# Giving the tensor engine a quarter of the mid-pass expert value sums, with deeper row rings, a two-slot weight ring and sample scores moved to PSUM bank 5

A Trainium2 kernel in raw Bass, reviewed for correctness before it was run.

## The reference

~~~python
import math
import jax, jax.numpy as jnp
from jax import lax
import numpy as np
D_MODEL = 1024
BATCH = 1
SEQ = 512
DEPTH = 2
DEC_BATCH = 8
DEC_SEQ = 8
PAST_LEN = 4096
PAGE_SIZE = 128
N_MEM = 256
D_CONV = D_MODEL
CONV_W = 3
D_SG = D_MODEL
SG_GROUPS = 8
SG_GROUP_DIM = D_SG // SG_GROUPS
CHUNK = 128
X_HEADS = 4
X_HEAD_DIM = D_MODEL // X_HEADS
N_KEYS = 128
N_EXPERTS = N_KEYS * N_KEYS
PEER_HEADS = 8
PEER_TOPK = 16
PEER_QDIM = 256
PEER_HALF = PEER_QDIM // 2
PEER_BLOCK = 128
EPS = 1e-6
N_IN = 3 * D_CONV + 2 * D_SG + 2 * D_MODEL
SPLITS = (D_CONV, 2 * D_CONV, 3 * D_CONV, 3 * D_CONV + D_SG, 3 * D_CONV + 2 * D_SG,
          3 * D_CONV + 2 * D_SG + D_MODEL)
kernel_name = 'hybrid_conv_sgu_peer_decoder_step'
def _rmsnorm(x, g):
    xf = x.astype(jnp.float32)
    y = xf * lax.rsqrt(jnp.mean(xf * xf, axis=-1, keepdims=True) + EPS)
    return (y * g).astype(x.dtype)
def _layernorm(x, g, b):
    xf = x.astype(jnp.float32)
    mu = jnp.mean(xf, axis=-1, keepdims=True)
    var = jnp.mean(jnp.square(xf - mu), axis=-1, keepdims=True)
    return ((xf - mu) * lax.rsqrt(var + EPS) * g + b).astype(x.dtype)
def _spatial_gate(vn, sg_w, sg_b):
    bn, L, _ = vn.shape
    c = min(CHUNK, L)
    n = L // c
    vr = vn.reshape(bn, n, c, SG_GROUPS, SG_GROUP_DIM)
    mask = jnp.tril(jnp.ones((c, c), dtype=bool))
    w = jnp.where(mask, sg_w[:, :c, :c], 0).astype(vn.dtype)
    mixed = jnp.einsum('gts,bnsgd->bntgd', w, vr) + sg_b[:, :c].T[:, :, None].astype(vn.dtype)
    return mixed.reshape(bn, L, D_SG)
def _mixer(h, conv_buf, p):
    proj = jnp.einsum('bld,dn->bln', h, p['w_in'])
    b_g, c_g, h_a, u, v, g_a, g_b = jnp.split(proj, SPLITS, axis=-1)
    z = c_g * h_a
    L = z.shape[1]
    zp = jnp.concatenate([conv_buf.astype(z.dtype), z], axis=1)
    conv = sum(p['conv_w'][j] * zp[:, j:j + L] for j in range(CONV_W))
    new_buf = zp[:, L:]
    o_a = jnp.einsum('blc,cd->bld', b_g * conv, p['w_a_out'])
    u = jax.nn.gelu(u)
    vn = _layernorm(jax.nn.gelu(v), p['sg_ln_g'], p['sg_ln_b'])
    s = _spatial_gate(vn, p['sg_w'], p['sg_b'])
    o_b = jnp.einsum('blc,cd->bld', u * s, p['w_b_out'])
    m = jax.nn.sigmoid(g_a) * o_a + jax.nn.sigmoid(g_b) * o_b
    return jnp.einsum('bld,de->ble', m, p['w_mix_o']), new_buf, vn
def _mem_kv(mem, g_mem, w_k, w_v):
    m = _rmsnorm(mem, g_mem)
    bn = mem.shape[0]
    k = jnp.einsum('bmd,de->bme', m, w_k).reshape(bn, N_MEM, X_HEADS, X_HEAD_DIM)
    v = jnp.einsum('bmd,de->bme', m, w_v).reshape(bn, N_MEM, X_HEADS, X_HEAD_DIM)
    return k, v
def _cross_attn(h, mem_k, mem_v, w_q, w_o):
    bn, L, _ = h.shape
    q = jnp.einsum('bld,de->ble', h, w_q).reshape(bn, L, X_HEADS, X_HEAD_DIM)
    s = jnp.einsum('blhe,bmhe->bhlm', q, mem_k.astype(q.dtype)).astype(jnp.float32) / math.sqrt(X_HEAD_DIM)
    pr = jax.nn.softmax(s, axis=-1).astype(h.dtype)
    o = jnp.einsum('bhlm,bmhe->blhe', pr, mem_v.astype(h.dtype)).reshape(bn, L, D_MODEL)
    return jnp.einsum('bld,de->ble', o, w_o)
def _peer(h, w_pq, sub_keys, peer_u, peer_v):
    bn, L, D = h.shape
    t = h.reshape(-1, D)
    T = t.shape[0]
    q = jnp.einsum('td,de->te', t, w_pq).reshape(T, PEER_HEADS, 2, PEER_HALF)
    s = jnp.einsum('thpk,hpnk->thpn', q, sub_keys.astype(q.dtype)).astype(jnp.float32)
    s1, i1 = lax.top_k(s[:, :, 0], PEER_TOPK)
    s2, i2 = lax.top_k(s[:, :, 1], PEER_TOPK)
    cand = (s1[..., :, None] + s2[..., None, :]).reshape(T, PEER_HEADS, PEER_TOPK * PEER_TOPK)
    cidx = (i1[..., :, None] * N_KEYS + i2[..., None, :]).reshape(T, PEER_HEADS, PEER_TOPK * PEER_TOPK)
    top_s, pos = lax.top_k(cand, PEER_TOPK)
    idx = jnp.take_along_axis(cidx, pos, axis=-1).reshape(T, PEER_HEADS * PEER_TOPK)
    g = jax.nn.softmax(top_s, axis=-1).reshape(T, PEER_HEADS * PEER_TOPK).astype(t.dtype)
    pad = (-T) % PEER_BLOCK
    tp = jnp.pad(t, ((0, pad), (0, 0))).reshape(-1, PEER_BLOCK, D)
    ip = jnp.pad(idx, ((0, pad), (0, 0))).reshape(-1, PEER_BLOCK, PEER_HEADS * PEER_TOPK)
    gp = jnp.pad(g, ((0, pad), (0, 0))).reshape(-1, PEER_BLOCK, PEER_HEADS * PEER_TOPK)
    def block(args):
        tb, ib, gb = args
        ue = jnp.take(peer_u, ib, axis=0).astype(tb.dtype)
        a = jax.nn.gelu(jnp.einsum('td,ted->te', tb, ue))
        ve = jnp.take(peer_v, ib, axis=0).astype(tb.dtype)
        return jnp.einsum('te,ted->td', gb * a, ve)
    out = lax.map(block, (tp, ip, gp)).reshape(-1, D)[:T]
    return out.reshape(bn, L, D)
def _layer(x, conv_buf, mem_k, mem_v, p):
    mo, new_buf, vn = _mixer(_rmsnorm(x, p['g_mix']), conv_buf, p)
    x = x + mo
    x = x + _cross_attn(_rmsnorm(x, p['g_xattn']), mem_k, mem_v, p['w_xq'], p['w_xo'])
    x = x + _peer(_rmsnorm(x, p['g_ffn']), p['w_pq'], p['sub_keys'], p['peer_u'], p['peer_v'])
    return x, new_buf, vn
def setup_inputs(seed: int = 0) -> dict:
    key = jax.random.key(seed)
    ks = jax.random.split(key, 32)
    f32 = jnp.float32
    def nrm(k, shape, scale):
        return jax.random.normal(k, shape, f32) * scale
    def gain(k, shape):
        return 1.0 + 0.01 * jax.random.normal(k, shape, f32)
    return {
        'x_prompt': nrm(ks[0], (BATCH, SEQ, D_MODEL), 1.0),
        'x_sample': nrm(ks[1], (DEC_BATCH, DEC_SEQ, D_MODEL), 1.0),
        'state_conv': nrm(ks[2], (DEPTH, DEC_BATCH, CONV_W - 1, D_CONV), 0.5),
        'cache_mem_k': nrm(ks[3], (DEPTH, DEC_BATCH, N_MEM, X_HEADS, X_HEAD_DIM), 1.0),
        'cache_mem_v': nrm(ks[4], (DEPTH, DEC_BATCH, N_MEM, X_HEADS, X_HEAD_DIM), 1.0),
        'mem_prompt': nrm(ks[5], (BATCH, N_MEM, D_MODEL), 1.0),
        'g_mix': gain(ks[6], (DEPTH, D_MODEL)),
        'w_in': nrm(ks[7], (DEPTH, D_MODEL, N_IN), D_MODEL ** -0.5),
        'conv_w': nrm(ks[8], (DEPTH, CONV_W, D_CONV), CONV_W ** -0.5),
        'w_a_out': nrm(ks[9], (DEPTH, D_CONV, D_MODEL), D_CONV ** -0.5),
        'sg_ln_g': gain(ks[10], (DEPTH, D_SG)),
        'sg_ln_b': nrm(ks[11], (DEPTH, D_SG), 0.01),
        'sg_w': nrm(ks[12], (DEPTH, SG_GROUPS, CHUNK, CHUNK), CHUNK ** -0.5),
        'sg_b': 1.0 + nrm(ks[13], (DEPTH, SG_GROUPS, CHUNK), 0.01),
        'w_b_out': nrm(ks[14], (DEPTH, D_SG, D_MODEL), D_SG ** -0.5),
        'w_mix_o': nrm(ks[15], (DEPTH, D_MODEL, D_MODEL), D_MODEL ** -0.5),
        'g_xattn': gain(ks[16], (DEPTH, D_MODEL)),
        'g_mem': gain(ks[17], (DEPTH, D_MODEL)),
        'w_xq': nrm(ks[18], (DEPTH, D_MODEL, D_MODEL), D_MODEL ** -0.5),
        'w_xk': nrm(ks[19], (DEPTH, D_MODEL, D_MODEL), D_MODEL ** -0.5),
        'w_xv': nrm(ks[20], (DEPTH, D_MODEL, D_MODEL), D_MODEL ** -0.5),
        'w_xo': nrm(ks[21], (DEPTH, D_MODEL, D_MODEL), D_MODEL ** -0.5),
        'g_ffn': gain(ks[22], (DEPTH, D_MODEL)),
        'w_pq': nrm(ks[23], (DEPTH, D_MODEL, PEER_HEADS * PEER_QDIM), D_MODEL ** -0.5),
        'sub_keys': nrm(ks[24], (DEPTH, PEER_HEADS, 2, N_KEYS, PEER_HALF), PEER_HALF ** -0.5),
        'peer_u': nrm(ks[25], (DEPTH, N_EXPERTS, D_MODEL), D_MODEL ** -0.5),
        'peer_v': nrm(ks[26], (DEPTH, N_EXPERTS, D_MODEL), PEER_HEADS ** -0.5),
        'g_final': gain(ks[27], (D_MODEL,)),
    }
def reference(x_prompt, x_sample, state_conv, cache_mem_k, cache_mem_v, mem_prompt,
              g_mix, w_in, conv_w, w_a_out, sg_ln_g, sg_ln_b, sg_w, sg_b, w_b_out, w_mix_o,
              g_xattn, g_mem, w_xq, w_xk, w_xv, w_xo,
              g_ffn, w_pq, sub_keys, peer_u, peer_v, g_final):
    xp, xs = x_prompt, x_sample
    conv_p, mk_p, mv_p, conv_s, sgv_s = [], [], [], [], []
    for l in range(DEPTH):
        p = dict(g_mix=g_mix[l], w_in=w_in[l], conv_w=conv_w[l], w_a_out=w_a_out[l],
                 sg_ln_g=sg_ln_g[l], sg_ln_b=sg_ln_b[l], sg_w=sg_w[l], sg_b=sg_b[l],
                 w_b_out=w_b_out[l], w_mix_o=w_mix_o[l], g_xattn=g_xattn[l],
                 w_xq=w_xq[l], w_xo=w_xo[l], g_ffn=g_ffn[l], w_pq=w_pq[l],
                 sub_keys=sub_keys[l], peer_u=peer_u[l], peer_v=peer_v[l])
        mk, mv = _mem_kv(mem_prompt, g_mem[l], w_xk[l], w_xv[l])
        zero_buf = jnp.zeros((xp.shape[0], CONV_W - 1, D_CONV), xp.dtype)
        xp, nb_p, _ = _layer(xp, zero_buf, mk, mv, p)
        conv_p.append(nb_p)
        mk_p.append(mk)
        mv_p.append(mv)
        xs, nb_s, vn_s = _layer(xs, state_conv[l], cache_mem_k[l], cache_mem_v[l], p)
        conv_s.append(nb_s)
        sgv_s.append(vn_s)
    y_prompt = _rmsnorm(xp, g_final)
    y_sample = _rmsnorm(xs, g_final)
    new_state_conv_p = jnp.stack(conv_p)
    new_mem_k_p = jnp.stack(mk_p)
    new_mem_v_p = jnp.stack(mv_p)
    new_state_conv_s = jnp.stack(conv_s)
    new_sg_v_s = jnp.stack(sgv_s)
    return (y_prompt, y_sample, new_state_conv_p, new_mem_k_p, new_mem_v_p, new_state_conv_s, new_sg_v_s)
_drawn_inputs = setup_inputs
def setup_inputs(seed=0):
    import zlib
    import numpy as np
    out = dict(_drawn_inputs(seed))
    spreads = {}
    factors = {'sg_ln_g': 3.119,
     'sg_ln_b': 4.023,
     'sg_b': 2.93,
     'g_xattn': 3.632,
     'g_mem': 4.733,
     'g_final': 38.063,
     'g_ffn': 3.34}
    for name, (base, spread) in spreads.items():
        noise = np.random.default_rng([zlib.crc32(name.encode()), seed]).standard_normal(out[name].shape)
        drawn = base * np.exp(spread * noise) if base else spread * noise
        out[name] = __import__('jax').numpy.asarray(drawn.astype(out[name].dtype))
    for name, factor in factors.items():
        out[name] = (out[name] * factor).astype(out[name].dtype)
    return out
~~~

## The kernel before

This version passed the check below.

Parts that the change does not touch are left out, as marked.

~~~python
from contextlib import ExitStack
import concourse.bass as bass
from concourse import mybir
P = 128
DM = 1024
KC = DM // P
SEQ, NSEQ, NDEC = 512, 8, 8
NS = NSEQ * NDEC
GROUPS = [[(0, P), (1, P)], [(2, P), (3, P), (4, NS)]]
GC = 2 * P
NTILE = 5
DEPTH, CW = 2, 3
HEADS, HD, NMEM = 4, 256, 256
MC = NMEM // P
PH, NK, TOPK = 8, 128, 16
NE = NK * NK
NSEL = PH * TOPK
EPS = 1e-6
UW = 512
SLOTS = 3
BLK = 4
UF = KC * UW
GRP = 4
NU, NV = 6, 6
WRING = 4
NDIAG = 6
TSLOT = 4
FULL_SLOTS = 3
LAG = 8
FIRST = 40
HEAD = 40
WIDE = 64
CLOSE = 56
OVER = 3
TILE1 = 54
LATEST = 20
CARRIED = (-50, -41, -32, -23, -14, -5, 14, 38)
CARRY = 54
SEGS = 9
DIAG_EARLY = 3
MERGE_LATE = 12
TOKEN_KINDS = ("v", "mo", "k", "vv", "xo")
BESIDE = 5
LOWEST = -3.0e38
WIDE_ROWS, NARROW = 4, 4
FLAT = WIDE_ROWS * TOPK
NCAND = FLAT + (TOPK - WIDE_ROWS) * NARROW
F32 = mybir.dt.float32
U32 = mybir.dt.uint32
U16 = mybir.dt.uint16
I32 = mybir.dt.int32
ALU = mybir.AluOpType
ACT = mybir.ActivationFunctionType
AX = mybir.AxisListType.X
def ncols(g):
    return GC + (NS if g else 0)
def tile_picks(rows):
    return NSEL * rows // P
def pass_picks(p):
    return sum(tile_picks(rows) for t, rows in GROUPS[p % 2])
def pick_base(p):
    return sum(pass_picks(q) for q in range(p))
def step_base(p):
    return pick_base(p)
STEPS_IN_ALL = sum(pass_picks(p) for p in range(2 * DEPTH)) + LAG
def topk_window(p, i):
    if p == 2 * DEPTH - 1:
        return step_base(p) + (CARRY + 2 if i == 1 else NSEL * (i - 1) + OVER), step_base(p) + NSEL * i - (8 if i == 1 else LATEST)
    if p % 2:
        return step_base(p) + (0, TILE1)[i - 1], step_base(p) + (TILE1, 2 * HEAD)[i - 1]
    if p:
        return step_base(p) + OVER, step_base(p) + NSEL - LATEST
    return step_base(p) + FIRST, step_base(p) + FIRST + WIDE
def topk_parts(p, i):
    return (18, 15) if GROUPS[p % 2][i][1] == P else (13, 10)
def head_steps(p):
    return (FIRST + LAG, 2 * HEAD, 0, 0)[p]
def pass_of_pick(m):
    return max(p for p in range(2 * DEPTH) if pick_base(p) <= m)
def groups_by_step(at):
    return min(at, STEPS_IN_ALL - LAG) // GRP
def phase_jobs(p):
    g = p % 2
    nt = len(GROUPS[g])
    fm, last = 8 * ncols(g) * 4 / 2290, 7.1
    def tm(i, n):
# ... lines 87 to 97 left out
    def wide(i):
        return 2 if GROUPS[g][i][1] == P else 1
    jobs += [(("v", i), "act", wide(i), tm(i, nt)) for i in range(nt)]
    if not p:
# ... lines 102 to 105 left out
            jobs += [(("lg",), "dve", 2, 1), (("lb",), "dve", 2, 2 * nt)]
        jobs += block("h", a, "dve") + block("b", a, "dve") + block("u", a, "act")
    if g:
        jobs += [(("zo",), "act", 2, 1)]
    jobs += [(("mx", c), "dve", 1, 2.5) for c in range(KC)]
    for a in range(2):
        jobs += block("ga", a, "act") + block("oa", a, "dve") + block("gb", a, "act") + block("ob", a, "dve")
    memory = [(("mt", m), "dve", 2, 1) for m in range(MC)]
    if not p:
        jobs += memory
    jobs += [(("mo", i), "dve", wide(i), tm(i, nt)) for i in range(nt)]
    if not g:
        if p:
            jobs += memory
        jobs += [(("k", m), "act", 2, tm(m, MC)) for m in range(MC)]
    values = [(("vv", m), "act", 2, tm(m, MC)) for m in range(MC)]
    if not g and p:
        jobs += values
    keys_turned = [(("kt", m), "act", 2, 1) for m in range(MC)]
    if p:
        jobs += keys_turned
    jobs += [(("n", 1, i), "dve", 2, 2 if i or g else 14) for i in range(nt)]
    if not p:
        jobs += keys_turned
    jobs += [(("q", c), "act", 1, fm) for c in range(KC)]
    keys = [[(("kb", b, m), "act", 2, 2.6) for m in range(MC)] if g else [] for b in range(NSEQ)]
    jobs += [(("s", 0), "act", 2, 4), (("s", 1), "act", 2, 4)]
    if not p:
        jobs += values
    jobs += keys[0] + [(("pt", 0), "act", 2, 2)] + keys[1] + [(("pt", 1), "act", 2, 2)]
    for b in range(2, NSEQ):
        jobs += keys[b]
    if g:
        jobs += [(("ss",), "act", 2, 5)]
    for c in range(KC):
        jobs += [(("o", c), "act", 1, 1)]
        if g and c == BESIDE:
            jobs += [(("pt", 2), "dve", 1, 1)]
    if g:
        jobs += [(("os", b), "act" if b == NSEQ - 1 else "none", 1, 2.5) for b in range(NSEQ)]
        jobs += [(("ot",), "act", 1, 3)]
    if p:
        jobs += [(("fg",), "row", 2, 2)]
    jobs += [(("xo", i), "dve", wide(i), tm(i, nt)) for i in range(nt)]
    norms = [(("n", 2, i), "act", 2, 2) for i in range(nt)]
    jobs += norms[:-1] + [(("sk", 0), "act", 2, 2), (("sk", 1), "act", 2, 2)] + norms[-1:]
    for h in range(PH):
        jobs += [(("pq", c), "act", 1, fm) for c in queries_before(h)]
        jobs += [(("sc", h), "act", 2, 2)]
    return jobs
def carries(p):
    return p == 2 * DEPTH - 1
def head_groups(p):
    sizes = (1, 1, 2, 2, 2) if p == 0 or carries(p) else (2, 2, 2, 1, 1)
    return [(sum(sizes[:k]), n) for k, n in enumerate(sizes)]
def queries_before(h):
    if h == 0:
        return (0, 1)
    return tuple(range(2 if h == 1 else 2 * h + 2, min(2 * h + 4, 2 * PH)))
def places(p):
    mine = phase_jobs(p)
    late = [k for k, j in enumerate(mine) if j[0] == ("pq", 0)][0]
    early = [k for k, j in enumerate(mine) if j[0] == ("c", 0)][0]
    if p == 0:
        score = {("sc", h): (0, 0, 3, 8, 13, 18, 24, 29)[h] for h in range(PH)}
        at, out = 0, []
        for j in mine:
            at = score.get(j[0], at)
            out.append(at)
        return out
    begin, end = step_base(p - 1) + (FIRST if p == 1 else LAG + 2), step_base(p)
    if p % 2:
        stretches = [(0, late, begin, end - CLOSE)]
    else:
        stretches = [(0, early, begin, step_base(p - 1) + 2 * HEAD), (early, late, step_base(p - 1) + 2 * HEAD, end - CLOSE)]
    if carries(p):
        first, since = late, end - CLOSE
        for h in range(PH):
            after = [k for k, j in enumerate(mine) if j[0] == ("sc", h)][0] + 1
            stretches.append((first, after, since, end + CARRIED[h]))
            first, since = after, end + CARRIED[h]
    else:
        stretches.append((late, len(mine), end - CLOSE, end - OVER - 6))
    out = []
    for a, b, s0, s1 in stretches:
        total, past = sum(j[3] for j in mine[a:b]), 0.0
        for j in mine[a:b]:
            past += j[3]
            out.append(s0 + round((s1 - s0) * past / total))
    return out
def plan_jobs():
    jobs, index, bank, before, turn, ahead, starts = [], {}, {}, {}, {}, {}, {}
    spans = plan_sums()[1]
    held_by_sums = [(first + LAG, step)
                    for first, after, at, step in spans]
    user, counts, cursor = {}, {"act": 0, "dve": 0, "row": 0, "none": 0}, 0
    for p in range(2 * DEPTH):
        mine = phase_jobs(p)
        place = places(p)
        names = [j[0] for j in mine]
        for k, (name, owner, width, cost) in enumerate(mine):
            name = (p, *name)
            index[name] = len(jobs)
            jobs.append((name, owner))
            if name[1] == "ss":
                at = 6
            elif name[1:3] == ("n", 2) and name[3] < len(GROUPS[p % 2]) - 1:
                at = bank[p, "xo", name[3]]
                cursor = at + width
            elif name[1] == "os" and name[2]:
                at = bank[p, "os", 0]
            else:
                held = ("kb", 0, 0) in names[:k + 1] and ("o", BESIDE) not in names[:k]
                since = max(place[k - 1] if k else 0, step_base(p - 1) + 1 if p else 0)
                if name[1] in ("v", "mo", "k", "vv", "xo"):
                    since = starts.get((p, name[1], 0), since)
                summing = any(a <= place[k] + 2 and since <= b + 1 for a, b in held_by_sums) or name[1] in ("pq", "sc")
                top = 6 if held or summing else 8
                low = 2 if carries(p) and place[k] > step_base(p) - 16 else 0
                cursor += cursor % width
                if cursor < low or cursor + width > top:
                    cursor = low
                at = cursor
                cursor += width
            bank[name] = at
            before[name] = sorted({user[b] for b in range(at, at + width) if b in user}, key=lambda n: index[n])
            if name[1] == "os" and name[2]:
                before[name] = []
            for b in range(at, at + width):
                user[b] = name
            counts[owner] += 1
            turn[name] = counts[owner]
            ahead[name] = place[k]
            starts[name] = max(place[k - 1] if k else 0, step_base(p - 1) + 1 if p else 0)
            if name[1] in ("v", "mo", "k", "vv", "xo"):
                starts[name] = starts[p, name[1], 0]
    return jobs, index, bank, before, turn, ahead, starts
def plan_units(index):
    units, last = [], []
    def add(p, kind, n, *job):
        units.append((p, kind, n))
        last.append(index[(p, *job)])
    def add_block(p, kind, a):
        add(p, kind, a, kind, BLK * a + BLK - 1)
    for p in range(2 * DEPTH):
        g = p % 2
        nt = len(GROUPS[g])
        for n in range(2):
            add(p, "v", n, "v", nt - 1)
        for a in range(2):
            for kind in "chbu":
# ... lines 257 to 268 left out
        if not p:
            for n in range(2):
                add(p, "vv", n, "vv", MC - 1)
        if g:
            for b in range(0, NSEQ, 2):
                add(p, "kb", b // 2, "kb", b + 1, MC - 1)
            for b in range(0, NSEQ, 2):
                add(p, "vb", b // 2, "os", b + 1)
        for n in range(2):
            add(p, "xo", n, "xo", nt - 1)
        for a in range(PH // 2):
            add_block(p, "pq", a)
    return units, last
def norm_parts(p, n):
    nt = len(GROUPS[p % 2])
    if p == 0 and n == 0:
        return [(i, i + 1) for i in range(nt)]
    return [(0, nt)] if n == 0 or n == 1 and p % 2 == 0 else [(0, nt - 1), (nt - 1, nt)]
def plan_peer():
    return [(p, i, t, rows) for p in range(2 * DEPTH) for i, (t, rows) in enumerate(GROUPS[p % 2])]
def plan_sums():
    on_pe, spans = {}, []
    def span(first, after, step, keep=lambda m: True, bank=6):
        kept = [m for m in range(first, after) if keep(m)]
        for m in kept:
            on_pe[m] = len(spans)
        spans.append((kept[0], kept[-1] + 1, bank, step))
    for p in range(2 * DEPTH):
        b, n = pick_base(p), pass_picks(p)
        head = max(head_steps(p) - LAG, 0)
        if p + 1 < 2 * DEPTH:
            if head:
                span(b, b + head, step_base(p) + head + LAG + MERGE_LATE)
            span(b + n - (tile_picks(NS) if p % 2 else CLOSE), b + n, step_base(p + 1) + LAG + 1, lambda m: p % 2 or m % 4)
            continue
        at = b
        for i, (t, rows) in enumerate(GROUPS[p % 2]):
            end = at + tile_picks(rows)
            since = at + 4 if i and rows == P else at
            span(at, end, step_base(p) + end - b + LAG, lambda m: (m % 3 or not i and m >= b + CARRY or rows < P) and m >= since)
            at = end
    return on_pe, spans
def decoder_step(nc, A, O):
    jobs, JOB, BANK, BEFORE, TURN, AHEAD, STARTS = plan_jobs()
    peer_tiles = plan_peer()
    picks = [(q, k) for q, tile in enumerate(peer_tiles) for k in range(tile_picks(tile[3]))]
    on_pe, spans = plan_sums()
    pe_turn, dve_turn = {}, {}
    for m in range(len(picks)):
        of = pe_turn if m in on_pe else dve_turn
        of[m] = len(of)
    dve_order = sorted(dve_turn)
    pe_first = {min(m for m in on_pe if on_pe[m] == i): i for i in range(len(spans))}
    pe_last = {max(m for m in on_pe if on_pe[m] == i): i for i in range(len(spans))}
    tile_last = {m: q for m, (q, k) in enumerate(picks) if k == tile_picks(peer_tiles[q][3]) - 1}
    width = {name: j[2] for p in range(2 * DEPTH) for name, j in (((p, *j[0]), j) for j in phase_jobs(p))}
    units, unit_last = plan_units(JOB)
    UNIT = {u: i for i, u in enumerate(units)}
    owner = dict(jobs)
    with ExitStack() as ctx:
        def sb(name, shape, dt=F32):
            return ctx.enter_context(nc.sbuf_tensor(name, shape, dt))
        def sem(name):
            s = ctx.enter_context(nc.semaphore(name))
            sems.append(s)
            return s
        sems = []
        X = sb("X", [P, NTILE, DM])
        NM = GC + NS
        RH = sb("RH", [P, KC * NM])
        RB = sb("RB", [P, 5 * DM])
        RV = sb("RV", [P, 3 * DM])
        W = sb("W", [P, SLOTS * UF])
        T = sb("T", [P, FULL_SLOTS, DM])
        urow = sb("urow", [P, NU, DM])
        vrow = sb("vrow", [P, NV, DM])
        KV = sb("KV", [P, 4 * DM])
        TMP = sb("TMP", [P, 1620])
        ident = sb("ident", [P, P])
        tri = sb("tri", [P, P])
        tri64 = sb("tri64", [NS, NS])
        own = sb("own", [P, 2 * NS - NDEC])
        steps_of = sb("steps_of", [P, TOPK, TOPK], U16)
        eps = sb("eps", [P, 1])
        zcarry = sb("zcarry", [P, KC, CW - 1])
        PAR = sb("PAR", [6 * KC, P])
        PARC = sb("PARC", [P, 6 * KC])
# ... lines 356 to 374 left out
        GV = sb("GV", [72, P])
# ... lines 376 to 381 left out
        ps = ctx.enter_context(nc.psum_tensor("ps", [P, 8, 512], F32))
        F = KC * NM
        hT = RH[:, :].rearrange("p (c n) -> p c n", c=KC)
        state = RH[0:2 * NSEQ, 0:DM]
        sgw8 = RH[0:NS, DM:DM + 64].rearrange("p (g s) -> p g s", g=KC)
        sgw64 = RH[0:NS, DM + 64:DM + 64 + 8 * NS].rearrange("p (g s) -> p g s", g=KC)
        F1 = RB[:, 0:F].rearrange("p (c n) -> p c n", c=KC)
        F2 = RB[:, F:2 * F].rearrange("p (c n) -> p c n", c=KC)
        LN_ROW, FFN_ROW = 32, 64
# ... lines 391 to 401 left out
        S = [RB[:, 0:2 * DM], KV[:, 0:2 * DM], RB[:, 2 * DM:3 * DM]]
        XN = RV[:, :].rearrange("p (t d) -> p t d", t=3)
        VT = XN
        XN_APART = RB[:, 2 * DM:5 * DM].rearrange("p (t d) -> p t d", t=3)
        mT_of = [RV[:, 0:KC * ncols(g)].rearrange("p (c n) -> p c n", c=KC) for g in range(2)]
        PT = RV[:, 0:8 * GC].rearrange("p (i n) -> p i n", i=8)
        probs_of = [[RB[:, F + DM:F + 2 * DM], RB[:, F:F + DM]], [RV[:, 2 * DM:3 * DM], RB[:, F:F + DM]]]
        sgT = KV[:, 2 * DM:3 * DM].rearrange("p (g t) -> p g t", g=KC)
        sgT64 = KV[0:NS, 3 * DM:3 * DM + 8 * NS].rearrange("p (g t) -> p g t", g=KC)
        kT = KV[:, 0:2 * DM].rearrange("p (c n) -> p c n", c=KC)
        vmem = KV[:, 2 * DM:4 * DM].rearrange("p (m d) -> p m d", m=MC)
# ... lines 413 to 415 left out
        NZ = CW - 1 + GC
# ... lines 417 to 437 left out
        def normed(q):
            if peer_tiles[q][3] < P:
                return RV[:, 2 * DM:3 * DM]
            return T[:, sum(1 for tile in peer_tiles[:q] if tile[3] == P) % FULL_SLOTS, :]
        def bias_of(p):
            return normed(tiles_to(p, 0) - 1) if p else first_bias
# ... lines 444 to 553 left out
        LAST_IN = {b: name for name, o in jobs for b in range(BANK[name], BANK[name] + width[name])}
        LAST_SC = [(p, "sc", PH - 1) for p in range(2 * DEPTH)]
# ... lines 556 to 585 left out
        def _(sp):
# ... lines 587 to 600 left out
            def load_sample():
                sp.dma_start(X[0:NS, 4, :], A["x_sample"].rearrange("b l d -> (b l) d")).then_inc(x_rest, 16)
            def load_vectors(p):
                load_early(p)
# ... lines 605 to 624 left out
            def store_values(p):
                l = layer_of(p)
                sp.wait_ge(vn_done, tiles_to(p, 2))
                sp.dma_start(O["new_sg_v_s"][l].rearrange("b l d -> (b l) d"), VT[0:NS, 2, :]).then_inc(vn_out, 16)
                await_evac(sp, (p, "zo"))
                sp.dma_start(O["new_state_conv_p"][l].rearrange("b j d -> (b j) d"), zlo[0:2, :]).then_inc(zlo_out, 16)
# ... lines 631 to 672 left out
            for i, (p, kind, n) in enumerate(units):
# ... lines 674 to 680 left out
                if i >= SLOTS:
# ... lines 682 to 688 left out
                    else:
                        sp.wait_ge(job_done, unit_last[i - SLOTS] + 1)
                if kind in ("kb", "vb"):
                    src = A["cache_mem_k" if kind == "kb" else "cache_mem_v"][layer_of(p), 2 * n:2 * n + 2]
# ... lines 693 to 697 left out
                else:
# ... lines 699 to 701 left out
                    dst = slot((p, kind, n))
                sp.dma_start(dst, src).then_inc(unit_in[i % SLOTS], 16)
            assert not asides
            await_job(sp, LAST_SC[-1])
# ... lines 706 to 715 left out
        def _(pool):
# ... lines 717 to 740 left out
            def gather_values(v):
                if v >= NV:
                    await_sum(pool, v - NV)
                gather(tables[1], vrow, v % NV, v).then_inc(v_in[v % NV], 16)
            for m in range(STEPS_IN_ALL):
                if m == NU:
                    for v in range(NV):
                        gather_values(v)
                if m < len(picks):
                    if m == 0 or turn_of_pick(m) > turn_of_pick(m - 1):
                        pool.wait_ge(idx_done, turn_of_pick(m))
                    if m >= NU:
                        pool.wait_ge(u_read, m - NU + 1)
                    gather(tables[0], urow, m % NU, m).then_inc(u_in[m % NU], 16)
                if m >= LAG + NV:
                    gather_values(m - LAG)
        @block.tensor
        def _(pe):
            started, holder, summed = [], {}, [0]
            on_pe_picks = sorted(on_pe)
            def begin(name):
# ... lines 762 to 765 left out
                if BANK[name] + width[name] > 6:
                    pe.wait_ge(merged, sum(1 for span in spans if span[3] <= STARTS[name]))
                for b in range(BANK[name], BANK[name] + width[name]):
                    holder[b] = name
            def end(ins):
                ins.then_inc(job_done, 1)
                if len(started) < len(jobs):
                    peer_to(STARTS[jobs[len(started)][0]])
            def peer_to(n):
                while summed[0] < len(on_pe_picks):
# ... lines 776 to 780 left out
                    if m in pe_first:
                        earlier = [j for j in range(k) if spans[j][2] == bank]
                        if earlier:
                            pe.wait_ge(merged, earlier[-1] + 1)
                        for b in (bank, bank + 1):
                            if b in holder:
                                await_evac(pe, holder.pop(b))
                    pe.wait_ge(diag_done, pe_turn[m] + 1)
                    pe.wait_ge(v_in[m % NV], 16 * (m // NV + 1))
                    rows = peer_tiles[picks[m][0]][3]
                    for b in range(2):
# ... lines 792 to 797 left out
            def await_unit(u):
                i = UNIT[u]
                pe.wait_ge(unit_in[i % SLOTS], 16 * (i // SLOTS + 1))
            def transposes(name, ins, rows_in, cols, step=P):
                begin(name)
# ... lines 803 to 815 left out
            def project_tokens(p, kind, src, tiles):
# ... lines 817 to 821 left out
                for n in range(2):
                    await_unit((p, kind, n))
                    for i, rows in enumerate(tiles):
                        if kind == "v" and not n:
                            await_evac(pe, (p, "n", 0, i))
                        for k in range(4 * n, 4 * n + 4):
                            if past < whole:
                                peer_to(first + (after - first) * past // whole)
                            past += 1
                            for a in range(2):
                                out = ps[:, BANK[p, kind, i] + a, :] if rows == P else halves((p, kind, i))[half_rows(a), :]
                                m = pe.matmul(out, src[:, k, i * P:i * P + rows],
                                              row_slot((p, kind, n))[:, k % 4, a * 512:(a + 1) * 512],
# ... lines 835 to 837 left out
                        if n and i + 1 < len(tiles):
                            m.then_inc(job_done, 1)
                end(m)
            def spread(name, row, rows, first):
                begin(name)
                for c in range(KC):
                    at = row + first + c
                    m = pe.matmul(pt(name)[:, c * P:(c + 1) * P], ident[row:row + rows, at:at + 1].to_broadcast([rows, P]),
                                  GV[row:row + rows, :], start=True, stop=True)
                end(m)
            def trunk(p):
                l, g = layer_of(p), p % 2
                mT, probs = mT_of[g], probs_of[g]
                tiles = GROUPS[g]
                nt = len(tiles)
                def norm_transposes(n, first=0, after=nt):
                    for i in range(first, after):
                        rows = tiles[i][1]
                        pe.wait_ge(xn_done, norms_to(p, n, i))
                        src = norm_rows(p, n, i)
                        transposes((p, "n", n, i), [src[0:rows, c * P:(c + 1) * P] for c in range(KC)], rows, P)
                    if n and after == nt and (p or n == 2):
                        await_evac(pe, (p, "n", n, nt - 1))
                pe.wait_ge(par_in, 64 * (p + 1))
# ... lines 862 to 870 left out
                if g:
                    pe.wait_ge(sg8_rep, l + 1)
                    transposes((p, "sw64"), [sgw64[:, c, :] for c in range(KC)], NS, NS, NS)
                norm_transposes(0)
                project_tokens(p, "v", hT, [rows for t, rows in tiles])
# ... lines 876 to 889 left out
                for c in range(KC):
# ... lines 891 to 894 left out
                    if g:
                        m = pe.matmul(out[:, GC:GC + NS], VT[0:NS, 2, c * P:(c + 1) * P], sgT64[:, c, :], start=True, stop=True)
                    end(m)
                made_by = {"oa": (p, "b", KC - 1), "ob": (p, "mx", KC - 1)}
                for a in range(2):
# ... lines 900 to 931 left out
                def prompt_scores(i):
                    begin((p, "s", i))
                    out = pt((p, "s", i))
                    for h in range(HEADS):
                        await_evac(pe, (p, "q", 2 * h + 1))
                        for e in range(2):
                            m = pe.matmul(out[:, h * NMEM:(h + 1) * NMEM], qT[:, 2 * h + e, i * P:(i + 1) * P],
                                          kT[:, 2 * h + e, :], start=(e == 0), stop=(e == 1))
                    end(m)
                def prob_transposes(i, rows):
                    pe.wait_ge(prob_done, tiles_to(p, i))
                    transposes((p, "pt", i), [probs[i % 2][:, j * P:(j + 1) * P] for j in range(8 if rows == P else 4)], P, P)
                def key_transposes(b):
                    await_unit((p, "kb", b // 2))
                    for m in range(MC):
                        transposes((p, "kb", b, m), [cached(p, "kb", b)[:, m, c * P:(c + 1) * P] for c in range(KC)], P, P)
                def sample_scores(b):
                    for m in range(MC):
                        await_evac(pe, (p, "kb", b, m))
                    pe.wait_ge(qs_done, NSEQ * l + b + 1)
                    out = halves((p, "ss"))
                    for j in range(2):
                        for e in range(2):
                            for a in range(2):
                                c = 2 * (2 * a + j) + e
                                last = pe.matmul(out[half_rows(a), j * NMEM:(j + 1) * NMEM], qS[b][:, c, :], kbT[b % 2][:, c, :],
                                                 start=(b == 0 and e == 0 and j == 0), stop=(b == NSEQ - 1 and e == 1 and j == 1))
                    return last
                prompt_scores(0)
                prompt_scores(1)
                if not p:
                    project_tokens(p, "vv", first_memT, [P] * MC)
                if g:
                    key_transposes(0)
                prob_transposes(0, P)
                if g:
                    key_transposes(1)
                prob_transposes(1, P)
                if g:
                    for b in BEFORE[p, "ss"]:
                        await_evac(pe, b)
                    pe.wait_ge(merged, sum(1 for span in spans if span[3] <= STARTS[p, "kb", 0, 0]))
                    sample_scores(0)
                    for b in range(2, NSEQ):
                        key_transposes(b)
                        sample_scores(b - 1)
                    last = sample_scores(NSEQ - 1)
                    started.append((p, "ss"))
                    for b in (6, 7):
                        holder[b] = (p, "ss")
                    end(last)
                await_evac(pe, (p, "pt", 1))
                for c in range(KC):
                    begin((p, "o", c))
                    for m in range(MC):
                        last = pe.matmul(ps[:, BANK[p, "o", c], 0:GC], vmem[:, m, c * P:(c + 1) * P],
                                         PT[:, (c // 2) * 2 + m, :], start=(m == 0), stop=(m == MC - 1))
                    end(last)
                    if g and c == BESIDE:
                        prob_transposes(2, NS)
                if g:
                    out = halves((p, "os", 0))
                    for b in range(NSEQ):
                        await_unit((p, "vb", b // 2))
                        begin((p, "os", b))
                        pe.wait_ge(ps_done, NSEQ * l + b + 1)
                        for j in range(2):
                            for m in range(MC):
                                for a in range(2):
                                    h = 2 * a + j
                                    last = pe.matmul(out[half_rows(a), j * HD:(j + 1) * HD], pS[b][:, 2 * (2 * j + m) + a, :],
                                                     cached(p, "vb", b)[:, m, h * HD:(h + 1) * HD],
                                                     start=(b == 0 and m == 0 and j == 0),
                                                     stop=(b == NSEQ - 1 and m == MC - 1 and j == 1))
                        end(last)
                    await_evac(pe, (p, "os", NSEQ - 1))
                    transposes((p, "ot"), [probs[0][:, c * P:(c + 1) * P] for c in range(KC // 2)], P, P)
                    await_evac(pe, (p, "ot"))
                await_evac(pe, (p, "o", KC - 1))
                if p:
                    pe.wait_ge(ffn_in, 16 * (p + 1))
                    spread((p, "fg"), FFN_ROW, KC, 0)
                project_tokens(p, "xo", oT, [rows for t, rows in tiles])
# ... lines 1015 to 1019 left out
                for h in range(PH):
# ... lines 1021 to 1023 left out
                    await_evac(pe, (p, "pq", 2 * h + 1))
                    for i, (t, rows) in enumerate(tiles):
                        for j in range(2):
                            col = i * 256 + j * P
                            m = pe.matmul(ps[score_place(i, rows, h)[0], BANK[p, "sc", h] + col // 512, col % 512:col % 512 + P],
                                          qp[h % 3][:, j, i * P:i * P + rows], skT[:, 2 * h + j, :], start=True, stop=True)
                    end(m)
            pe.wait_ge(const_done, 1)
            for p in range(2 * DEPTH):
# ... lines 1033 to 1036 left out
        def _(act):
# ... lines 1038 to 1040 left out
            def gate_exp(p, i):
                nh = tile_picks(GROUPS[p % 2][i][1]) // TOPK
                act.wait_ge(gexp_in, turns_to(p, i))
                act.activation(tops[:, 0:nh, :], tops[:, 0:nh, :], ACT.Exp).then_inc(gexp_out, 1)
# ... lines 1045 to 1049 left out
            def final_square(t):
                act.wait_ge(x_final, len(peer_tiles) - NTILE + t + 1)
                rows = NS if t == NTILE - 1 else P
                ch.link(act.activation(final_place(t), X[0:rows, t, :], ACT.Square, accum_out=ssq[0:rows, t:t + 1]))
                act.activation(std[0:rows, t:t + 1], ssq[0:rows, t:t + 1], ACT.Sqrt, bias=eps[0:rows, :], scale=1.0 / DM).then_inc(final_sq, 1)
            def copy_rows(i):
# ... lines 1056 to 1060 left out
                else:
                    act.wait_ge(idx_done, turns_to(p, i))
                    act.wait_ge(u_read, step_base(p) + (i - 1) * NSEL)
                act.activation(rows_in_psum(i), normed(tiles_to(p, i) - 1), ACT.Copy).then_inc(rows_copied, 1)
            def group_exps(p, k):
                h0, n = head_groups(p)[k]
                for h in range(h0, h0 + n):
                    head_exp(p, h)
            asides = [(topk_steps(p, i, topk_parts(p, i)[1]), gate_exp, (p, i)) for p in range(2 * DEPTH) for i in range(1, len(GROUPS[p % 2]))]
            asides += [(final_steps(t)[0], final_square, (t,)) for t in range(NTILE - 1)]
            asides += [(step_base(2 * DEPTH - 1) + at, copy_rows, (i,)) for i, at in ((0, -8), (1, CARRY + 8), (2, 2 * NSEL - LATEST + GRP))]
            asides.sort(key=lambda a: a[0])
            def peer_to(n):
                while asides and asides[0][0] <= n:
# ... lines 1075 to 1078 left out
            def groups_to(until):
                n = groups_by_step(until)
                while groups[0] < n:
                    diagonals_to(sum_step(groups[0] * GRP) + GRP - LAG)
                    at = groups[0] % WRING
                    first = groups[0] * GRP
                    q, e = picks[first]
# ... lines 1086 to 1088 left out
                    if peer_tiles[q][1] == 0:
                        act.wait_ge(gate_done, PH * peer_tiles[q][0] + e // TOPK + 1)
                    ch.link(act.activation(gel[:, :], dots[:, at, :], ACT.Gelu_apprx_tanh))
                    for j in range(GRP):
                        w = act.activation(wts[:, at, j:j + 1], gel[:, j:j + 1], ACT.Copy,
                                           scale=gate[:, q % TSLOT, e + j:e + j + 1])
                    w.then_inc(w_done, 1)
# ... lines 1096 to 1123 left out
            def trunk(p):
# ... lines 1125 to 1128 left out
                def squares(n):
                    for first, after in norm_parts(p, n):
# ... lines 1131 to 1144 left out
                        ch.wait()
                        act.activation(std[:, first:after], ssq[:, first:after], ACT.Sqrt, bias=eps[:, :], scale=1.0 / DM).then_inc(sq_done, 1)
                if p == 1:
                    act.wait_ge(x_rest, 32)
# ... lines 1149 to 1175 left out
                if p:
                    act.wait_ge(idx_done, turns_to(p - 1, len(GROUPS[(p - 1) % 2]) - 1 if g == 0 else 0))
                for a in range(2):
                    for c in range(BLK * a, BLK * a + BLK):
# ... lines 1180 to 1286 left out
        def _(dve):
# ... lines 1288 to 1291 left out
            def merge(k):
                first, after, bank, step = spans[k]
                q = picks[after - 1][0]
                t, rows = peer_tiles[q][2:]
                dve.wait_ge(v_on_pe, max(pe_turn[m] for m in on_pe if on_pe[m] == k) + 1)
                before = [dve_turn[m] for m in dve_turn if sum_step(m) < step]
                if before:
# ... lines 1299 to 1301 left out
                else:
                    ch.link(dve.tensor_tensor(X[0:rows, t, half_cols(0)], X[0:rows, t, half_cols(0)], ps[half_rows(0), bank, :], ALU.add))
                    total = dve.tensor_tensor(X[0:rows, t, half_cols(1)], X[0:rows, t, half_cols(1)], ps[half_rows(1), bank, :], ALU.add)
                total.then_inc(merged, 1)
                dve.wait_ge(merged, k + 1)
                if after - 1 in tile_last:
                    finish(q)
            def dot(m):
                q, e = picks[m]
                n = m // GRP
                if m % GRP == 0 and n >= WRING:
                    dve.wait_ge(w_done, n - WRING + 1)
                dve.wait_ge(u_in[m % NU], 16 * (m // NU + 1))
                rows = normed(q)
                if streams_last(q):
# ... lines 1317 to 1321 left out
            def sum_up(m):
                q, e = picks[m]
                t = peer_tiles[q][2]
                dve.wait_ge(w_done, m // GRP + 1)
                dve.wait_ge(v_in[m % NV], 16 * (m // NV + 1))
                if dve_turn[m]:
                    dve.wait_ge(v_on_dve, dve_turn[m])
# ... lines 1329 to 1530 left out
            def trunk(p):
# ... lines 1532 to 1719 left out
                def ask(b):
                    dve.tensor_tensor(qS[b], qT[:, :, GC:GC + NS], only(b), ALU.mult).then_inc(qs_done, 1)
                def normalise(i, rows, name):
                    emptied(name)
# ... lines 1724 to 1780 left out
_INS = ["x_prompt", "x_sample", "state_conv", "cache_mem_k", "cache_mem_v", "mem_prompt", "g_mix", "w_in", "conv_w",
        "w_a_out", "sg_ln_g", "sg_ln_b", "sg_w", "sg_b", "w_b_out", "w_mix_o", "g_xattn", "g_mem", "w_xq", "w_xk",
        "w_xv", "w_xo", "g_ffn", "w_pq", "sub_keys", "peer_u", "peer_v", "g_final"]
_OUTS = [("y_prompt", (1, SEQ, DM)), ("y_sample", (NSEQ, NDEC, DM)),
# ... lines 1785 to 1787 left out
def kernel(**inputs):
# ... lines 1789 to 1794 left out
    for name in _INS:
        a = _np.ascontiguousarray(inputs[name])
        arrays[f"in_{name}_dram"] = a
        ins[name] = nc.dram_tensor(f"in_{name}_dram", a.shape, _mybir.dt.from_np(a.dtype), kind="ExternalInput").ap()
    for name, shape in _OUTS:
        outs[name] = nc.dram_tensor(f"out_{name}_dram", shape, F32, kind="ExternalOutput").ap()
# ... lines 1801 to 1804 left out
~~~

## The change

Until now, in the first three passes, the tensor engine summed expert values only at the head (passes 0 and 1) and the close, and the vector engine did the rest. The change also gives it every fourth pick (`SHARE = 4`) of the middle stretch, one accumulation span per tile, merged into `X` at the tile's end or where the close begins. Banks 6 and 7 are then almost always occupied by sums, so the sample scores move to bank 5 with width 1. The row rings grow to eight so that the engines may drift further apart, and the weight ring shrinks from three slots to two to pay for it.

~~~diff
--- before.py
+++ after.py
@@ -16,13 +16,13 @@
 NE = NK * NK
 NSEL = PH * TOPK
 EPS = 1e-6
 UW = 512
-SLOTS = 3
+SLOTS = 2
 BLK = 4
 UF = KC * UW
 GRP = 4
-NU, NV = 6, 6
+NU, NV = 8, 8
 WRING = 4
 NDIAG = 6
 TSLOT = 4
 FULL_SLOTS = 3
@@ -30,8 +30,9 @@
 FIRST = 40
 HEAD = 40
 WIDE = 64
 CLOSE = 56
+SHARE = 4
 OVER = 3
 TILE1 = 54
 LATEST = 20
 CARRIED = (-50, -41, -32, -23, -14, -5, 14, 38)
@@ -135,9 +136,9 @@
     jobs += keys[0] + [(("pt", 0), "act", 2, 2)] + keys[1] + [(("pt", 1), "act", 2, 2)]
     for b in range(2, NSEQ):
         jobs += keys[b]
     if g:
-        jobs += [(("ss",), "act", 2, 5)]
+        jobs += [(("ss",), "act", 1, 5)]
     for c in range(KC):
         jobs += [(("o", c), "act", 1, 1)]
         if g and c == BESIDE:
             jobs += [(("pt", 2), "dve", 1, 1)]
@@ -207,9 +208,9 @@
             name = (p, *name)
             index[name] = len(jobs)
             jobs.append((name, owner))
             if name[1] == "ss":
-                at = 6
+                at = 5
             elif name[1:3] == ("n", 2) and name[3] < len(GROUPS[p % 2]) - 1:
                 at = bank[p, "xo", name[3]]
                 cursor = at + width
             elif name[1] == "os" and name[2]:
@@ -219,9 +220,9 @@
                 since = max(place[k - 1] if k else 0, step_base(p - 1) + 1 if p else 0)
                 if name[1] in ("v", "mo", "k", "vv", "xo"):
                     since = starts.get((p, name[1], 0), since)
                 summing = any(a <= place[k] + 2 and since <= b + 1 for a, b in held_by_sums) or name[1] in ("pq", "sc")
-                top = 6 if held or summing else 8
+                top = 5 if held else 6 if summing else 8
                 low = 2 if carries(p) and place[k] > step_base(p) - 16 else 0
                 cursor += cursor % width
                 if cursor < low or cursor + width > top:
                     cursor = low
@@ -298,9 +299,17 @@
         head = max(head_steps(p) - LAG, 0)
         if p + 1 < 2 * DEPTH:
             if head:
                 span(b, b + head, step_base(p) + head + LAG + MERGE_LATE)
-            span(b + n - (tile_picks(NS) if p % 2 else CLOSE), b + n, step_base(p + 1) + LAG + 1, lambda m: p % 2 or m % 4)
+            close = b + n - (tile_picks(NS) if p % 2 else CLOSE)
+            at = b
+            for i, (t, rows) in enumerate(GROUPS[p % 2]):
+                end = at + tile_picks(rows)
+                first, after = max(at, b + head + MERGE_LATE), min(end, close)
+                if first < after:
+                    span(first, after, step_base(p) + after - b + LAG, lambda m: m % SHARE == SHARE - 1)
+                at = end
+            span(close, b + n, step_base(p + 1) + LAG + 1, lambda m: p % 2 or m % 4)
             continue
         at = b
         for i, (t, rows) in enumerate(GROUPS[p % 2]):
             end = at + tile_picks(rows)
@@ -969,17 +978,15 @@
                 prob_transposes(1, P)
                 if g:
                     for b in BEFORE[p, "ss"]:
                         await_evac(pe, b)
-                    pe.wait_ge(merged, sum(1 for span in spans if span[3] <= STARTS[p, "kb", 0, 0]))
                     sample_scores(0)
                     for b in range(2, NSEQ):
                         key_transposes(b)
                         sample_scores(b - 1)
                     last = sample_scores(NSEQ - 1)
                     started.append((p, "ss"))
-                    for b in (6, 7):
-                        holder[b] = (p, "ss")
+                    holder[BANK[p, "ss"]] = (p, "ss")
                     end(last)
                 await_evac(pe, (p, "pt", 1))
                 for c in range(KC):
                     begin((p, "o", c))
~~~

## The check

The check is the build for the chip, then a run in the instruction-level simulator with its race detector on. The run must end, and the outputs must be finite and agree with the reference within bounds. The ways it can end:

A. it passes
B. a data race: two accesses to the same memory (SBUF, PSUM or DRAM) that nothing orders, a PSUM bank conflict among them
C. a semaphore race: a wait that different increments can meet, or an increment or clear that is not ordered with a wait and can change what the wait sees
D. deadlock or hang: instructions wait on each other for ever, whether the build finds the cycle, the simulator stops, or the run times out
E. NaN or inf turns up in an output or on the way
F. wrong values: finite, but they differ from the reference by more than the check allows
G. a read of memory that was never written or still holds another tile's data, or an access out of bounds
H. the build refuses the kernel: no space, an operand or instruction that the hardware rules do not allow, or a check of the builder such as low-precision accumulation
I. the chip stops the program with an error

## The review, before the run

**Spans.** Pick bases are 0, 256, 576 and 832.
- Pass 0 now has kept first picks 0, 55, 131, 201, merged at steps 60, 136, 208, 265.
- Pass 1 has 256, 343, 387, 512, merged at 348, 392, 520, 585.
- Pass 2 has 591, 707, 777, merged at 712, 784, 841.

No span is empty, merge steps are unique and ascending, and each new span stays in one full tile, so `q = picks[after - 1][0]` is right. Taking a sum step as pick + LAG, the first sum of each new span, and of the span right behind it, comes after the previous merge. Among these the exception is pick 512, whose sum step 520 equals its predecessor's merge. Pass 3 already has that adjacency at 1087/1088, and `pe.wait_ge(merged, earlier[-1] + 1)` orders it.

**Tile ends.** Picks 127, 383, 511 and 703 are 3 mod 4, so they are now on PE. Their tiles finish through `if after - 1 in tile_last: finish(q)`. The span ending at 199 must not finish its tile, and does not. `merge` waits for the span's last PE turn and for all earlier DVE sums.

**Bank 5.** The `ss` matmuls write two 64-row halves by 2 × 256 columns, which is exactly one bank, so width 1 is honest. `top = 5 if held` keeps `kb`, `pt` and `o` up to `BESIDE` in banks 0–4; two-wide jobs get only 0–1 and 2–3. `BEFORE[p, "ss"]` therefore names the last user before the held stretch, and PE awaits its evacuation. Sums interleaved with the open `ss` group start in banks 6 and 7. The Trainium skill's page "PSUM — Partial Sum Buffer" says a starting matmul clears written-bits only in its own bank and quadrants, so the open group survives. Dropping the `merged` wait is right because `ss` no longer touches 6 or 7. Keys run with two slots, but for its banks each transpose waits only for evacuations of earlier jobs, so no cycle forms there.

**`os`.** Jobs 1–7 inherit `os` 0's bank without testing for sums. By estimate they fall near steps 180 and 755, inside spans (139,208) and (715,784), so `os` 0 gets a bank below 6.

**Row rings.** Values 0–7 are gathered at pool step 8, and value 8 at step 16 = LAG + NV. The last step, 1159, gathers value 1151, so none is skipped. Reuse is ordered by `await_sum(pool, v - NV)` and `u_read`. Mixed groups were already exercised by `m % 4` and `m % 3`.

**Weight ring.** Token projections need two units, one after the other, and there are two slots. The visible units are listed in PE order, so unit i needs only unit i−2 released. SP asides depend on units already issued, not on ring depth. SBUF is unchanged: one 16 KiB slot per partition is traded for four 4 KiB rows. Semaphores should grow by about three.

**Least trusted: progress between DVE and PE.** DVE at step s needs value s−8, whose gather needs sum s−16. PE may therefore trail by about eight steps, where six was allowed before. PE sums at job ends and inside `project_tokens`. The largest single gap in a middle stretch is pass 2's `("n", 1, 0)`, cost 14. About 440 cost units over steps 336–520 make that about six steps, which fits.

The new mid-trunk merges have no `MERGE_LATE` slack, so DVE stalls until PE has summed everything below the merge step.
- Step 136 falls near the last `ob` jobs, 392 near `mx`/`ga`, and 712 inside `mo`.
- Step 520 is the boundary before `pq`; 208 and 784 are among `pq`/`sc`.

At each place PE's current job needs only evacuations placed no later than the previous job. It then reaches `peer_to(STARTS[...])` and releases the merge. At 520 PE has already summed everything below 519 before the last norm transposes, and pick 511 follows at their end. ACT makes diagonals before it waits for its next job. This rests partly on unseen DVE and ACT code.

**Numerics.** The summation order changes slightly, in fp32 and on a path already used.

Safe: `halves` is already used for one-bank 64-row tiles, and five token banks fit in six without overlap.

Chances: A 0.71, B 0.06, C 0.02, D 0.11, E 0.01, F 0.03, G 0.02, H 0.03, I 0.01

Forecast: A

## The result

The version deadlocked.

~~~text
DeadlockException: Deadlock detected!
simulate(): machine quiescent with 10 timeline(s) still parked — deadlock:
  core 0 I-12717: parked on SemWait { wait: SyncWait { sync_type: semaphore, id: 104, ant_name: Some("row_spent"), wait_mode: sem_ge_imm, wait_value: Some(1), wait_reg: None }, receive_overhead_ns: 12 }
  core 0 I-19466: parked on DeviceAcquire { device: Engine { engine: Activation, component: WAIT_STAGE }, role: OTHER, parts: DeviceParts { mask: 65535, mode: 0 } }
  core 0 I-19466: parked on SemWait { wait: SyncWait { sync_type: semaphore, id: 103, ant_name: Some("dve_evac"), wait_mode: sem_ge_imm, wait_value: Some(106), wait_reg: None }, receive_overhead_ns: 8 }
  core 0 I-19468: parked on DeviceAcquire { device: Engine { engine: Activation, component: WAIT_STAGE }, role: OTHER, parts: DeviceParts { mask: 65535, mode: 0 } }
  core 0 I-2010: parked on SemWait { wait: SyncWait { sync_type: semaphore, id: 164, ant_name: Some("v_on_pe"), wait_mode: sem_ge_imm, wait_value: Some(72), wait_reg: None }, receive_overhead_ns: 8 }
  core 0 I-243: parked on SemWait { wait: SyncWait { sync_type: semaphore, id: 101, ant_name: Some("half_read"), wait_mode: sem_ge_imm, wait_value: Some(8), wait_reg: None }, receive_overhead_ns: 0 }
  core 0 I-26224: parked on SemWait { wait: SyncWait { sync_type: semaphore, id: 100, ant_name: Some("job_done"), wait_mode: sem_ge_imm, wait_value: Some(282), wait_reg: None }, receive_overhead_ns: 7 }
  core 0 I-26226: parked on DeviceAcquire { device: Engine { engine: DVE, component: WAIT_STAGE }, role: OTHER, parts: DeviceParts { mask: 65535, mode: 0 } }
  core 0 I-26229: parked on DeviceAcquire { device: Engine { engine: DVE, component: WAIT_STAGE }, role: OTHER, parts: DeviceParts { mask: 65535, mode: 0 } }
  core 0 I-32952: parked on DeviceAcquire { device: Engine { engine: DVE, component: WAIT_STAGE }, role: OTHER, parts: DeviceParts { mask: 65535, mode: 0 } }
  Core 0: PE waits for DVE, DVE waits for PE.
  Core 0: PE is stuck at I-12717 (EventSemaphore, just before kernel.py:842): row_spent (Sem104) is 0 and must be >= 1. DVE I-26256 (EventSemaphore, just before kernel.py:1327) would add 1, but comes 20 instructions after I-26224, where DVE is stuck; 2 more instructions would add to it.
  Core 0: DVE is stuck at I-26224 (TensorTensor, kernel.py:1569): job_done (Sem100) is 281 and must be >= 282. PE I-12758 (Matmult, kernel.py:842) would add 1, but comes 38 instructions after I-12717, where PE is stuck; 347 more instructions would add to it.
[cut]
~~~

## The repair

A later version passed the same check. Against the failing version:

~~~diff
--- before.py
+++ after.py
@@ -22,22 +22,22 @@
 UF = KC * UW
 GRP = 4
 NU, NV = 8, 8
 WRING = 4
 NDIAG = 6
 TSLOT = 4
 FULL_SLOTS = 3
 LAG = 8
 FIRST = 40
+THIRD = 32
 HEAD = 40
 WIDE = 64
 CLOSE = 56
-SHARE = 4
 OVER = 3
 TILE1 = 54
 LATEST = 20
 CARRIED = (-50, -41, -32, -23, -14, -5, 14, 38)
 CARRY = 54
 SEGS = 9
 DIAG_EARLY = 3
 MERGE_LATE = 12
 TOKEN_KINDS = ("v", "mo", "k", "vv", "xo")
@@ -69,19 +69,19 @@
         return step_base(p) + (CARRY + 2 if i == 1 else NSEL * (i - 1) + OVER), step_base(p) + NSEL * i - (8 if i == 1 else LATEST)
     if p % 2:
         return step_base(p) + (0, TILE1)[i - 1], step_base(p) + (TILE1, 2 * HEAD)[i - 1]
     if p:
         return step_base(p) + OVER, step_base(p) + NSEL - LATEST
     return step_base(p) + FIRST, step_base(p) + FIRST + WIDE
 def topk_parts(p, i):
     return (18, 15) if GROUPS[p % 2][i][1] == P else (13, 10)
 def head_steps(p):
-    return (FIRST + LAG, 2 * HEAD, 0, 0)[p]
+    return (FIRST + LAG, 2 * HEAD, THIRD + LAG, 0)[p]
 def pass_of_pick(m):
     return max(p for p in range(2 * DEPTH) if pick_base(p) <= m)
 def groups_by_step(at):
     return min(at, STEPS_IN_ALL - LAG) // GRP
 def phase_jobs(p):
     g = p % 2
     nt = len(GROUPS[g])
     fm, last = 8 * ncols(g) * 4 / 2290, 7.1
     def tm(i, n):
@@ -131,19 +131,19 @@
     jobs += [(("q", c), "act", 1, fm) for c in range(KC)]
     keys = [[(("kb", b, m), "act", 2, 2.6) for m in range(MC)] if g else [] for b in range(NSEQ)]
     jobs += [(("s", 0), "act", 2, 4), (("s", 1), "act", 2, 4)]
     if not p:
         jobs += values
     jobs += keys[0] + [(("pt", 0), "act", 2, 2)] + keys[1] + [(("pt", 1), "act", 2, 2)]
     for b in range(2, NSEQ):
         jobs += keys[b]
     if g:
-        jobs += [(("ss",), "act", 1, 5)]
+        jobs += [(("ss",), "act", 2, 5)]
     for c in range(KC):
         jobs += [(("o", c), "act", 1, 1)]
         if g and c == BESIDE:
             jobs += [(("pt", 2), "dve", 1, 1)]
     if g:
         jobs += [(("os", b), "act" if b == NSEQ - 1 else "none", 1, 2.5) for b in range(NSEQ)]
         jobs += [(("ot",), "act", 1, 3)]
     if p:
         jobs += [(("fg",), "row", 2, 2)]
@@ -203,31 +203,31 @@
     for p in range(2 * DEPTH):
         mine = phase_jobs(p)
         place = places(p)
         names = [j[0] for j in mine]
         for k, (name, owner, width, cost) in enumerate(mine):
             name = (p, *name)
             index[name] = len(jobs)
             jobs.append((name, owner))
             if name[1] == "ss":
-                at = 5
+                at = 6
             elif name[1:3] == ("n", 2) and name[3] < len(GROUPS[p % 2]) - 1:
                 at = bank[p, "xo", name[3]]
                 cursor = at + width
             elif name[1] == "os" and name[2]:
                 at = bank[p, "os", 0]
             else:
                 held = ("kb", 0, 0) in names[:k + 1] and ("o", BESIDE) not in names[:k]
                 since = max(place[k - 1] if k else 0, step_base(p - 1) + 1 if p else 0)
                 if name[1] in ("v", "mo", "k", "vv", "xo"):
                     since = starts.get((p, name[1], 0), since)
                 summing = any(a <= place[k] + 2 and since <= b + 1 for a, b in held_by_sums) or name[1] in ("pq", "sc")
-                top = 5 if held else 6 if summing else 8
+                top = 6 if held or summing else 8
                 low = 2 if carries(p) and place[k] > step_base(p) - 16 else 0
                 cursor += cursor % width
                 if cursor < low or cursor + width > top:
                     cursor = low
                 at = cursor
                 cursor += width
             bank[name] = at
             before[name] = sorted({user[b] for b in range(at, at + width) if b in user}, key=lambda n: index[n])
             if name[1] == "os" and name[2]:
@@ -294,27 +294,19 @@
         for m in kept:
             on_pe[m] = len(spans)
         spans.append((kept[0], kept[-1] + 1, bank, step))
     for p in range(2 * DEPTH):
         b, n = pick_base(p), pass_picks(p)
         head = max(head_steps(p) - LAG, 0)
         if p + 1 < 2 * DEPTH:
             if head:
                 span(b, b + head, step_base(p) + head + LAG + MERGE_LATE)
-            close = b + n - (tile_picks(NS) if p % 2 else CLOSE)
-            at = b
-            for i, (t, rows) in enumerate(GROUPS[p % 2]):
-                end = at + tile_picks(rows)
-                first, after = max(at, b + head + MERGE_LATE), min(end, close)
-                if first < after:
-                    span(first, after, step_base(p) + after - b + LAG, lambda m: m % SHARE == SHARE - 1)
-                at = end
-            span(close, b + n, step_base(p + 1) + LAG + 1, lambda m: p % 2 or m % 4)
+            span(b + n - (tile_picks(NS) if p % 2 else CLOSE), b + n, step_base(p + 1) + LAG + 1, lambda m: p % 2 or m % 4)
             continue
         at = b
         for i, (t, rows) in enumerate(GROUPS[p % 2]):
             end = at + tile_picks(rows)
             since = at + 4 if i and rows == P else at
             span(at, end, step_base(p) + end - b + LAG, lambda m: (m % 3 or not i and m >= b + CARRY or rows < P) and m >= since)
             at = end
     return on_pe, spans
 def decoder_step(nc, A, O):
@@ -973,25 +965,27 @@
                 if g:
                     key_transposes(0)
                 prob_transposes(0, P)
                 if g:
                     key_transposes(1)
                 prob_transposes(1, P)
                 if g:
                     for b in BEFORE[p, "ss"]:
                         await_evac(pe, b)
+                    pe.wait_ge(merged, sum(1 for span in spans if span[3] <= STARTS[p, "kb", 0, 0]))
                     sample_scores(0)
                     for b in range(2, NSEQ):
                         key_transposes(b)
                         sample_scores(b - 1)
                     last = sample_scores(NSEQ - 1)
                     started.append((p, "ss"))
-                    holder[BANK[p, "ss"]] = (p, "ss")
+                    for b in (6, 7):
+                        holder[b] = (p, "ss")
                     end(last)
                 await_evac(pe, (p, "pt", 1))
                 for c in range(KC):
                     begin((p, "o", c))
                     for m in range(MC):
                         last = pe.matmul(ps[:, BANK[p, "o", c], 0:GC], vmem[:, m, c * P:(c + 1) * P],
                                          PT[:, (c // 2) * 2 + m, :], start=(m == 0), stop=(m == MC - 1))
                     end(last)
                     if g and c == BESIDE:
~~~

## Which parts matter

Each of these was run through the same check:

- only the part of the repair at lines 31 to 31 (from `HEAD = 40`) of the failing version: deadlocked, as before
- only the part of the repair at lines 140 to 140 (from `jobs += [(("ss",), "act", 1, 5)]`) of the failing version: deadlocked, as before
- only the part of the repair at lines 303 to 311 (from `close = b + n - (tile_picks(NS) if p % 2 else CLOSE)`) of the failing version: passed the check
- only the part of the repair at lines 982 to 988 (from `sample_scores(0)`) of the failing version: deadlocked, as before

## Why

**The fault.** The new middle spans reduce the banks that `plan_jobs` hands out. In pass 1 the `fg` row and the `xo` tiles then no longer fit side by side.

`plan_jobs` sets `summing` from `held_by_sums`, and `top = 5 if held else 6 if summing else 8`.
- Before the change, pass 0 had spans over steps 8–60 and 209–265. The trunk jobs of pass 1 between them had eight banks, except in the `held` stretch.
- The added loop makes spans over 63–136 and 139–208. The gaps are too small for any job, so every job there gets at most six.

The jobs around the output projection are `(("fg",), "row", 2, 2)`, then `xo` 0, 1 and 2 of widths 2, 2 and 1. Together they need seven banks.
- With `top` 8, `fg` at bank c is followed by c+2, c+4 and c+6 modulo 8, so there is no overlap.
- With `top` 6, `fg` at 0 gives `xo` 2, 4, 0. At 2 it gives 4, 0, 2. At 4 it gives 0, 2, 4. Whichever bank `fg` has, `xo` 2 lands on it, and `BEFORE` of `xo` 2 names `fg`.

`project_tokens` runs `for n in range(2)` outside the tile loop. Every tile is therefore written at n = 0 before any is finished at n = 1, and the bank of `xo` 2 is needed before `xo` 0 can complete.

**The order of events.** Counted from the line markers, kernel.py:842 is the matmul in `project_tokens`.
- On PE, the `fg` spread comes first, then the wait `row_spent` >= 1, then the matmuls of `xo`. The `job_done` increment to 282 comes 38 instructions after the wait.
- On DVE, the `TensorTensor` waiting for `job_done` 282 comes first. The increment of `row_spent` comes 20 instructions later.

PE waits for DVE to spend the `fg` row, and DVE waits for PE to finish the first `xo` tile.

Two counts fix the place. `fg` is the only printed job with owner "row" and occurs in passes 1, 2 and 3. The tool likewise has `row_spent` at 0, one increment pending and two more to come. The parked wait `v_on_pe` >= 72 is 40 head picks, 19 of the span from 55, and 13 of the span from 131. That is pick 179, inside the span held over 139–208.

By the same arithmetic pass 3 would meet the same collision under the pass-2 spans; the run did not get that far. Pass 2 has two `xo` tiles, and its 2 + 4 banks just fit in six.

**The repair.** The part at lines 303–311 alone passed the check. It deletes the middle spans, so no span of `held_by_sums` reaches `fg` and `xo`, `top` is 8 again, and the seven banks are disjoint. This is a cure, at the price of the shared sums in the middle.

Three other parts each left the deadlock when run alone: the constant at line 31, the width of `ss` at line 140, and the score block at 982–988. The run that passed kept `ss` in bank 5, `SLOTS = 2` and `NU, NV = 8, 8`, so none of these causes it without the middle spans. The `head_steps` entry, `at = 6` and the reworded `top` line were not run alone. Outside the `held` stretch the `top` line gives 6 under `summing` either way.

**Not settled.** The DVE code that reads the `fg` row is left out. Whether the row must outlive `xo`, or could be copied out before the first `xo` addition, is not shown. Such a copy, or a span that merges before `fg` begins, might allow the middle spans to stay. Neither was run.

## On a chip

It would hang there too. The waits are real semaphore waits in each engine's program order, and the Trainium skill's page "Debugging Trainium Hangs" lists an unsatisfiable set of semaphore waits as a cause of a kernel hang, reported as an execution timeout. The tool message names the next increment of each semaphore, and each lies behind the other engine's wait.

## The review in hindsight

The review fell short at "five token banks fit in six without overlap". The count is right for the tiles of one projection, but it leaves out the `fg` row, spread just before `xo` and still unspent. In the printed job list `fg` has width 2 and its own owner "row". Its gain belongs to the norm after cross attention, which comes after `xo`. Adding 2 + 2 + 2 + 1 against `top` = 6 gives seven, and stepping the cursor puts `xo` 2 on the bank of `fg`.

A second step, made only for the places of the merges, would not have caught it either: "PE's current job needs only evacuations placed no later than the previous job." That treats an evacuation as finished once its job is placed. For `fg` the DVE frees the row only after its wait on `xo` 0. The DVE lines are left out, but the reference shows the norm taking the sum that `xo` completes.

The review asked where merges could stall progress between DVE and PE. Outside the `held` stretch it asked what the new spans do to bank assignment for `os` and for the token tiles alone, not for those tiles together with `fg`. Moving `ss` to bank 5, which it judged safe, did no harm in the run with only the spans removed: that run kept the move and passed.

## What to carry to other kernels

When a change keeps PSUM banks busy for longer, recount every place where the remaining jobs used to get the full set, including operands parked in PSUM across later jobs. Add the widths of everything live together, and step the allocator's cursor through the new limit. If a bank is reused, place its release in the other engine's program order. A release that comes after a wait on the reusing job, or on any job that the reusing engine finishes only after it has taken the bank, is a cycle.
